# A change to a kernel

A Trainium2 kernel in Tile. Each change is traced through the code before it is run; then its result is given, and at the end why.

## The inputs

From the reference program:

~~~python
D_MODEL = 2048
BATCH = 1
SEQ = 256
DEPTH = 2
N_A = DEPTH // 2
N_B = DEPTH - N_A
EPS = 1e-6
D_FF = 4 * D_MODEL
GLA_HEADS = 4
GLA_DK = (D_MODEL // 2) // GLA_HEADS
GLA_DV = D_MODEL // GLA_HEADS
GLA_GATE_RANK = 16
GLA_GATE_TAU = 16.0
GLA_CHUNK = 64
GLA_QK = GLA_HEADS * GLA_DK
GLA_VV = GLA_HEADS * GLA_DV
GLA_IN = 2 * GLA_QK + 2 * GLA_VV + GLA_GATE_RANK
SWA_HEAD_DIM = 64
SWA_Q_HEADS = D_MODEL // SWA_HEAD_DIM
SWA_KV_HEADS = SWA_Q_HEADS // 8
SWA_GROUP = SWA_Q_HEADS // SWA_KV_HEADS
SWA_WINDOW = 128
SWA_BLOCK = 128
kernel_name = "yoco_gla_swa_sink_hybrid"
_drawn_inputs = setup_inputs
def setup_inputs(seed: int = 0) -> dict:
    key = jax.random.key(seed)
    ks = jax.random.split(key, 20)
    n = jax.random.normal
    f = jnp.float32
    D = D_MODEL
    kvw = SWA_KV_HEADS * SWA_HEAD_DIM
    return {
        "x": n(ks[0], (BATCH, SEQ, D), f),
        "norm_mix": 1.0 + 0.02 * n(ks[1], (DEPTH, D), f),
        "norm_mlp": 1.0 + 0.02 * n(ks[2], (DEPTH, D), f),
        "mlp_w1": n(ks[3], (DEPTH, D, D_FF), f) * D ** -0.5,
        "mlp_w2": n(ks[4], (DEPTH, D_FF, D), f) * D_FF ** -0.5,
        "a_w_in": n(ks[5], (N_A, D, GLA_IN), f) * D ** -0.5,
        "a_w_g2": n(ks[6], (N_A, GLA_GATE_RANK, GLA_QK), f) * GLA_GATE_RANK ** -0.5,
        "a_b_g": 0.1 * n(ks[7], (N_A, GLA_QK), f),
        "a_g_o": 1.0 + 0.02 * n(ks[8], (N_A, GLA_DV), f),
        "a_w_o": n(ks[9], (N_A, GLA_VV, D), f) * GLA_VV ** -0.5,
        "kv_norm": 1.0 + 0.02 * n(ks[10], (D,), f),
        "kv_w_k": n(ks[11], (D, kvw), f) * D ** -0.5,
        "kv_w_v": n(ks[12], (D, kvw), f) * D ** -0.5,
        "kv_g_k": 1.0 + 0.02 * n(ks[13], (SWA_HEAD_DIM,), f),
        "b_w_q": n(ks[14], (N_B, D, SWA_Q_HEADS * SWA_HEAD_DIM), f) * D ** -0.5,
        "b_g_q": 1.0 + 0.02 * n(ks[15], (N_B, SWA_HEAD_DIM), f),
        "b_sinks": 0.5 * n(ks[16], (N_B, SWA_Q_HEADS), f),
        "b_w_o": n(ks[17], (N_B, SWA_Q_HEADS * SWA_HEAD_DIM, D), f) * D ** -0.5,
    }
def setup_inputs(seed=0):
    import zlib
    import numpy as np
    out = dict(_drawn_inputs(seed))
    spreads = {}
    factors = {'a_g_o': 5.132, 'kv_norm': 8.0, 'kv_g_k': 8.0, 'b_g_q': 8.0, 'b_sinks': 34.54}
    for name, (base, spread) in spreads.items():
        noise = np.random.default_rng([zlib.crc32(name.encode()), seed]).standard_normal(out[name].shape)
        drawn = base * np.exp(spread * noise) if base else spread * noise
        out[name] = __import__('jax').numpy.asarray(drawn.astype(out[name].dtype))
    for name, factor in factors.items():
        out[name] = (out[name] * factor).astype(out[name].dtype)
    return out
~~~

## The kernel

This version passes the check below.

~~~python
from contextlib import ExitStack
import concourse.bass as bass
import concourse.tile as tile
from concourse import mybir
from concourse.masks import make_identity
from concourse._compat import with_exitstack
F32 = mybir.dt.float32
F32R = mybir.dt.float32r
I32 = mybir.dt.int32
AF = mybir.ActivationFunctionType
ALU = mybir.AluOpType
AX = mybir.AxisListType
PSUM = bass.MemoryType.PSUM
P = 128
T = 256
NT = T // P
D = 2048
KT = D // P
C = 512
NC4 = D // C
FF = 8192
EPS = 1e-6
H = 4
DK = 256
DV = 512
RANK = 16
TAU = 16.0
GLR0 = 6144
LEVELS = (64, 32, 16, 8, 4, 2, 1)
HD = 64
GRP = 8
NEG = -3.0e38
WS = 3
WHL = 2
WPRI = 100
LV = 2
MX = 2
SQ = (2, 3)
SA = (3, 5)
SB = (7, 9)
SC = (9, 11)
@with_exitstack
def yoco_kernel(ctx: ExitStack, tc: tile.TileContext, x, norm_mix, norm_mlp, mlp_w1, mlp_w2, a_w_in, a_w_g2, a_b_g,
                a_g_o, a_w_o, kv_norm, kv_w_k, kv_w_v, kv_g_k, b_w_q, b_g_q, b_sinks, b_w_o, out):
    nc = tc.nc
    x = x[0]
    out = out[0]
    const = ctx.enter_context(tc.tile_pool(name="const", bufs=1))
    xp = ctx.enter_context(tc.tile_pool(name="xp", bufs=1))
    actp = ctx.enter_context(tc.tile_pool(name="actp", bufs=8))
    wp = ctx.enter_context(tc.tile_pool(name="wp", bufs=2))
    sm = ctx.enter_context(tc.tile_pool(name="sm", bufs=2))
    psA = ctx.enter_context(tc.tile_pool(name="psA", bufs=4, space=PSUM))
    psT = ctx.enter_context(tc.tile_pool(name="psT", bufs=2, space=PSUM))
    psM = ctx.enter_context(tc.tile_pool(name="psM", bufs=2, space=PSUM))
    due, now = {}, [0]
    def later(n, fn):
        due.setdefault(now[0] + n, []).append(fn)
    def tick():
        now[0] += 1
        for fn in due.pop(now[0], ()):
            fn()
    def mm(o, l, r, start=True, stop=True, **kw):
        nc.tensor.matmul(o, lhsT=l, rhs=r, start=start, stop=stop, **kw)
    xn = []
    for c in range(NC4):
        xn.append(actp.tile([P, NT, C], F32, name="xn", tag="ah" if c % 2 else "al"))
        nc.scalar.dma_start(out=xn[c], in_=x[:, c * C:(c + 1) * C].rearrange("(t p) n -> p t n", p=P))
    ident = const.tile([P, P], F32, name="ident")
    make_identity(nc, ident)
    identr = const.tile([P, P], F32R, name="identr")
    nc.vector.tensor_copy(out=identr, in_=ident)
    ones = const.tile([P, P], F32, name="ones")
    nc.gpsimd.memset(ones, 1.0)
    graw = const.tile([80, P], F32, name="graw")
    for i, src in enumerate((norm_mix[0], norm_mlp[0], norm_mix[1], norm_mlp[1], kv_norm)):
        nc.gpsimd.dma_start(out=graw[16 * i:16 * (i + 1), :], in_=src.rearrange("(k p) -> k p", p=P))
    gT = const.tile([P, 80], F32, name="gT")
    gps = psM.tile([P, C], F32, name="gps", tag="ms")
    nc.tensor.transpose(out=gps[:, :80], in_=graw, identity=ident[:80, :80])
    nc.vector.tensor_copy(out=gT, in_=gps[:, :80])
    G_MIX0, G_MLP0, G_MIX1, G_MLP1, G_KV = (16 * i for i in range(5))
    mhalf = const.tile([P, 8], F32, name="mhalf")
    nc.gpsimd.memset(mhalf, -0.5)
    def split_w(parts, step=4):
        ws = wp.tile([P, 4, C], F32, name="ws", tag="ws", bufs=WS)
        wh = wp.tile([P, 4, C], F32R, name="wh", tag="wh", bufs=WHL)
        wl = wp.tile([P, 4, C], F32R, name="wl", tag="wl", bufs=WHL)
        with tc.high_priority(offset=WPRI):
            for k in range(0, 4, step):
                ks = slice(k, k + step)
                o = 0
                for ap in parts:
                    n = ap.shape[1]
                    nc.sync.dma_start(out=ws[:, ks, o:o + n],
                                      in_=ap[k * P:(k + step) * P].rearrange("(k p) n -> p k n", p=P))
                    o += n
                nc.scalar.copy(out=wh[:, ks, :o], in_=ws[:, ks, :o])
                nc.vector.tensor_sub(out=wl[:, ks, :o], in0=ws[:, ks, :o], in1=wh.bitcast(F32)[:, ks, :o])
        return wh, wl
    def piece(w, col, n=C):
        return lambda kq: [w[kq * C:(kq + 1) * C, col:col + n]]
    def gemm_mov(src, act, evac, first=None, step=4):
        accs = []
        def run(kq):
            if kq == 0:
                accs.extend(psA.tile([P, C], F32, name="acc", tag="acc") for _ in range(NT))
                if first:
                    for t in range(NT):
                        first(t, accs[t])
            wh, wl = split_w(src(kq), step)
            ah, al = act[kq]
            for k in range(4):
                for t in range(NT):
                    tt = slice(t * P, (t + 1) * P)
                    st, sp = not first and kq == 0 and k == 0, kq == 3 and k == 3
                    mm(accs[t], ah[:, k, tt], wh[:, k], st, False, skip_group_check=True)
                    mm(accs[t], ah[:, k, tt], wl[:, k], False, False, skip_group_check=True)
                    mm(accs[t], al[:, k, tt], wh[:, k], False, sp, skip_group_check=True)
                if k == 1:
                    tick()
            if kq == 3:
                for t in range(NT):
                    evac(t, accs[t])
            tick()
        return run
    def gemm_sta(src, act, evac, widths=(P, P, P, P), step=4):
        nf = len(widths)
        accs = []
        def run(kq):
            if kq == 0:
                accs.extend(psA.tile([P, 2, T], F32, name="acc", tag="acc") for _ in range((nf + 1) // 2))
            wh, wl = split_w(src(kq), step)
            ah, al = act[kq]
            for k in range(4):
                for f in range(nf):
                    st, sp = kq == 0 and k == 0 and f % 2 == 0, kq == 3 and k == 3
                    o = accs[f // 2][:widths[f], f % 2, :]
                    fs = slice(f * P, f * P + widths[f])
                    mm(o, wh[:, k, fs], ah[:, k], st, False, skip_group_check=True)
                    mm(o, wl[:, k, fs], ah[:, k], False, False, skip_group_check=True)
                    mm(o, wh[:, k, fs], al[:, k], False, sp, skip_group_check=True)
                if k == 1:
                    tick()
            if kq == 3:
                for b, acc in enumerate(accs):
                    evac(b, acc)
            tick()
        return run
    def go_all(run):
        for kq in range(4):
            run(kq)
    def new_act():
        return (actp.tile([P, 4, T], F32R, name="ah", tag="ah"), actp.tile([P, 4, T], F32R, name="al", tag="al"))
    def scaled(act, kt, src, gcol):
        ah, al = act
        nc.scalar.activation(out=ah[:, kt], in_=src, func=AF.Copy, scale=gcol)
        nc.vector.scalar_tensor_tensor(out=al[:, kt], in0=src, scalar=gcol, in1=ah.bitcast(F32)[:, kt], op0=ALU.mult,
                                       op1=ALU.subtract)
    def rsqrt(o, v, src, mul, n):
        nc.vector.tensor_scalar(out=v, in0=src, scalar1=mul, scalar2=EPS, op0=ALU.mult, op1=ALU.add)
        nc.gpsimd.tensor_tensor(out=o, in0=v, in1=mhalf[:, :n], op=ALU.pow)
    def new_ss():
        return sm.tile([P, 2, T], F32, name="ss", tag="ss")
    def add_ss(ss, xt, init):
        if init:
            nc.gpsimd.tensor_mul(out=ss, in0=xt, in1=xt)
            return
        sq = sm.tile([P, 2, T], F32, name="sq", tag="sq")
        nc.gpsimd.tensor_mul(out=sq, in0=xt, in1=xt)
        nc.gpsimd.tensor_add(out=ss, in0=ss, in1=sq)
    def rstd_of(r, ss):
        ps = psM.tile([P, C], F32, name="rps", tag="ms")
        for t in range(NT):
            for j in range(2):
                mm(ps[:, t:t + 1], ss[:, j, t * P:(t + 1) * P], ones[:, 0:1], j == 0, j == 1)
        v = sm.tile([P, NT], F32, name="rv", tag="rv")
        rsqrt(r, v, ps[:, :NT], 1.0 / D, NT)
    def along(rb, r):
        ps = psM.tile([P, C], F32, name="rps", tag="ms")
        for t in range(NT):
            rw = sm.tile([P, P], F32, name="rw", tag="rw")
            nc.vector.tensor_scalar(out=rw, in0=ones, scalar1=r[:, t:t + 1], scalar2=None, op0=ALU.mult)
            mm(ps[:, t * P:(t + 1) * P], rw, ident)
        nc.scalar.copy(out=rb, in_=ps[:, :T])
    def twice(rb):
        return rb.rearrange("p (o n) -> p o n", o=1).broadcast_to([P, 2, T])
    xt = [xp.tile([P, 4, T], F32, name=f"xt{c}") for c in range(NC4)]
    ssq = sm.tile([P, NT, NC4], F32, name="ssq", tag="ssq", bufs=1)
    act0 = []
    for c in range(NC4):
        act0.append(new_act())
        for kk in range(2):
            tp = psT.tile([P, 2, T], F32, name="tp", tag="tp")
            for k in range(2):
                for t in range(NT):
                    kt = 2 * kk + k
                    nc.tensor.transpose(out=tp[:, k, t * P:(t + 1) * P], in_=xn[c][:, t, kt * P:(kt + 1) * P],
                                        identity=ident)
            for k in range(2):
                kt = 2 * kk + k
                scaled(act0[c], kt, tp[:, k], gT[:, G_MIX0 + c * 4 + kt:G_MIX0 + c * 4 + kt + 1])
            nc.vector.tensor_copy(out=xt[c][:, 2 * kk:2 * kk + 2], in_=tp)
    for c in range(NC4):
        for t in range(NT):
            junk = sm.tile([P, C], F32, name="junk", tag="junk", bufs=1)
            nc.scalar.activation(out=junk, in_=xn[c][:, t], func=AF.Square, accum_out=ssq[:, t, c:c + 1])
    sst = sm.tile([P, NT], F32, name="sst", tag="sst", bufs=1)
    nc.vector.tensor_reduce(out=sst, in_=ssq, axis=AX.X, op=ALU.add)
    rstd = sm.tile([P, NT], F32, name="rstd", tag="rstd")
    rsqrt(rstd, sst, sst, 1.0 / D, NT)
    rb = sm.tile([P, T], F32, name="rb", tag="rb")
    later(6, lambda: along(rb, rstd))
    rb2 = twice(rb)
    ga = ExitStack()
    gp = ga.enter_context(tc.tile_pool(name="gp", bufs=1))
    g2 = ga.enter_context(tc.tile_pool(name="g2", bufs=2))
    cum = gp.tile([P, P], F32, name="cum")
    nc.gpsimd.memset(cum, 1.0 / TAU)
    nc.gpsimd.affine_select(out=cum, in_=cum, compare_op=ALU.is_ge, fill=0.0, base=0, pattern=[[1, P]],
                            channel_multiplier=-1)
    masks = {}
    for s in LEVELS:
        nb = P // (2 * s)
        m = gp.tile([P, nb, s], F32, name=f"mask{s}")
        nc.gpsimd.memset(m, 1.0)
        nc.gpsimd.affine_select(out=m, in_=m, compare_op=ALU.is_ge, fill=0.0, base=0, pattern=[[-2 * s, nb], [0, s]],
                                channel_multiplier=1)
        nc.gpsimd.affine_select(out=m, in_=m, compare_op=ALU.is_ge, fill=0.0, base=s - 1,
                                pattern=[[2 * s, nb], [0, s]], channel_multiplier=-1)
        masks[s] = m
    go = gp.tile([P, DV], F32, name="go")
    nc.gpsimd.dma_start(out=go, in_=a_g_o[0].rearrange("(o n) -> o n", o=1).broadcast_to([P, DV]))
    wg2 = gp.tile([P, 1024], F32, name="wg2")
    nc.gpsimd.dma_start(out=wg2[96:112, :], in_=a_w_g2[0])
    nc.gpsimd.dma_start(out=wg2[112:113, :], in_=a_b_g)
    zin = gp.tile([P, T], F32, name="zin")
    nc.gpsimd.memset(zin[96:128, :], 1.0)
    def evac_glr(b, acc):
        nc.vector.tensor_mul(out=zin[96:112, :], in0=acc[96:112, 0, :], in1=rb[96:112, :])
    la = [actp.tile([P, 1024], F32, name="la", tag="ah") for _ in range(NT)]
    bT, qT, kTt = ([actp.tile([P, 4, NT, P], F32, name=n, tag=tag) for _ in range(2)]
                   for n, tag in (("bT", "ah"), ("qT", "al"), ("kTt", "al")))
    AT = gp.tile([P, 3, H, P], F32, name="AT")
    nc.gpsimd.memset(AT, 0.0)
    def gate(t, hh):
        cs = slice(hh * C, (hh + 1) * C)
        zp = psM.tile([P, C], F32, name="zp", tag="ms")
        mm(zp, zin[96:113, t * P:(t + 1) * P], wg2[96:113, cs])
        e = g2.tile([P, C], F32, name="e", tag="e")
        nc.scalar.activation(out=e, in_=zp, func=AF.Abs)
        nc.scalar.activation(out=e, in_=e, func=AF.Exp, scale=-1.0)
        nc.scalar.activation(out=e, in_=e, func=AF.Ln, bias=1.0)
        nc.vector.scalar_tensor_tensor(out=la[t][:, cs], in0=zp, scalar=0.0, in1=e, op0=ALU.min, op1=ALU.subtract)
    def cumsum(c2):
        bp = psM.tile([P, 2, NT, P], F32, name="bp", tag="ms")
        for j in range(2):
            for t in range(NT):
                mm(bp[:, j, t, :], la[t][:, (2 * c2 + j) * P:(2 * c2 + j + 1) * P], cum)
        nc.scalar.copy(out=bT[c2 // 2][:, 2 * (c2 % 2):2 * (c2 % 2) + 2], in_=bp)
    def level(s, hp):
        nb = P // (2 * s)
        def v(a):
            return a[hp].rearrange("p c t (b n) -> p (c t b) n", n=2 * s)
        m = g2.tile([P, 4, NT, P], F32, name="mlev", tag="mlev")
        mv = m.rearrange("p c t (b n) -> p (c t b) n", n=2 * s)
        b, q, k = v(bT), v(qT), v(kTt)
        n = 4 * NT * nb
        ref = b[:, :, s - 1:s].broadcast_to([P, n, s])
        nc.vector.tensor_sub(out=mv[:, :, s:], in0=b[:, :, s:], in1=ref)
        if s > 1:
            nc.gpsimd.tensor_sub(out=mv[:, :, :s], in0=ref, in1=b[:, :, :s])
            nc.scalar.activation(out=m, in_=m, func=AF.Exp)
            nc.gpsimd.tensor_mul(out=mv[:, :, :s], in0=mv[:, :, :s], in1=k[:, :, :s])
        else:
            nc.scalar.activation(out=mv[:, :, s:], in_=mv[:, :, s:], func=AF.Exp)
            nc.gpsimd.tensor_copy(out=mv[:, :, :s], in_=k[:, :, :s])
        nc.vector.tensor_mul(out=mv[:, :, s:], in0=mv[:, :, s:], in1=q[:, :, s:])
        later(LV, lambda: level_gram(s, hp, m))
    def level_gram(s, hp, m):
        nb = P // (2 * s)
        gp_ = psM.tile([P, NT, 2, nb, s], F32, name="gram", tag="ms")
        for t in range(NT):
            for h in range(2):
                for d in range(2):
                    rhs = m[:, 2 * h + d, t, :].rearrange("p (b n) -> p b n", n=2 * s)[:, :, s:]
                    mm(gp_[:, t, h], m[:, 2 * h + d, t, :], rhs, d == 0, d == 1)
        for t in range(NT):
            dst = AT[:, t, 2 * hp:2 * hp + 2, :].rearrange("p h (b n) -> p h b n", n=2 * s)[:, :, :, s:]
            mk = masks[s].rearrange("p (o b) n -> p o b n", o=1).broadcast_to([P, 2, nb, s]).bitcast(I32)
            nc.vector.copy_predicated(out=dst, mask=mk, data=gp_[:, t])
    def diag(hp):
        gp_ = psM.tile([P, NT, 2, P], F32, name="gram", tag="ms")
        for t in range(NT):
            for h in range(2):
                for d in range(2):
                    mm(gp_[:, t, h], kTt[hp][:, 2 * h + d, t], qT[hp][:, 2 * h + d, t], d == 0, d == 1)
        mk = ident.rearrange("p (o n) -> p o n", o=1).broadcast_to([P, 2, P]).bitcast(I32)
        for t in range(NT):
            nc.vector.copy_predicated(out=AT[:, t, 2 * hp:2 * hp + 2], mask=mk, data=gp_[:, t])
    def cross(hp):
        b, q, k = bT[hp], qT[hp], kTt[hp]
        m = g2.tile([P, 4, NT, P], F32, name="mlev", tag="mlev")
        ref = b[:, :, 0, P - 1:P].broadcast_to([P, 4, P])
        nc.vector.tensor_sub(out=m[:, :, 0], in0=ref, in1=b[:, :, 0])
        nc.scalar.activation(out=m[:, :, 0], in_=m[:, :, 0], func=AF.Exp)
        nc.scalar.activation(out=m[:, :, 1], in_=b[:, :, 1], func=AF.Exp)
        nc.gpsimd.tensor_mul(out=m[:, :, 0], in0=m[:, :, 0], in1=k[:, :, 0])
        nc.vector.tensor_mul(out=m[:, :, 1], in0=m[:, :, 1], in1=q[:, :, 1])
        def gram():
            gp_ = psM.tile([P, 2, P], F32, name="gram", tag="ms")
            for h in range(2):
                for d in range(2):
                    mm(gp_[:, h], m[:, 2 * h + d, 0], m[:, 2 * h + d, 1], d == 0, d == 1)
            nc.scalar.copy(out=AT[:, 2, 2 * hp:2 * hp + 2], in_=gp_)
        later(LV, gram)
    w_in = a_w_in[0]
    go_all(gemm_sta(piece(w_in, GLR0 - 96, 112), act0, evac_glr, widths=(112,), step=1))
    for hh in range(2):
        for t in range(NT):
            later(1 + 2 * hh + t, lambda t=t, hh=hh: gate(t, hh))
    for c2 in range(4):
        later(8 + c2, lambda c2=c2: cumsum(c2))
    for c in range(2):
        def evac_k(b, acc, c=c):
            o = kTt[c][:, 2 * b:2 * b + 2].rearrange("p c t n -> p c (t n)")
            nc.vector.tensor_mul(out=o, in0=acc, in1=rb2)
        def evac_q(b, acc, c=c):
            o = qT[c][:, 2 * b:2 * b + 2].rearrange("p c t n -> p c (t n)")
            nc.vector.scalar_tensor_tensor(out=o, in0=acc, scalar=DK ** -0.5, in1=rb2, op0=ALU.mult, op1=ALU.mult)
        go_all(gemm_sta(piece(w_in, 1024 + c * C), act0, evac_k))
        go_all(gemm_sta(piece(w_in, c * C), act0, evac_q))
        later(2, lambda c=c: diag(c))
        for i, s in enumerate(LEVELS):
            later(1 + 2 * i, lambda s=s, c=c: level(s, c))
        later(1 + 2 * len(LEVELS), lambda c=c: cross(c))
    vs, gs = {}, {}
    def mix(h, t, act):
        op = psM.tile([P, DV], F32, name="op", tag="ms")
        if t == 0:
            mm(op, AT[:, 0, h], vs[h, 0])
        else:
            mm(op, AT[:, 2, h], vs[h, 0], True, False)
            mm(op, AT[:, 1, h], vs[h, 1], False, True)
        junk = sm.tile([P, C], F32, name="junk", tag="junk", bufs=1)
        ov = sm.tile([P, 2], F32, name="ov", tag="ov")
        nc.scalar.activation(out=junk, in_=op, func=AF.Square, accum_out=ov[:, 0:1])
        rsqrt(ov[:, 1:2], ov[:, 0:1], ov[:, 0:1], 1.0 / DV, 1)
        og = g2.tile([P, DV], F32, name="og", tag="og")
        nc.vector.scalar_tensor_tensor(out=og, in0=op, scalar=ov[:, 1:2], in1=gs[h, t], op0=ALU.mult, op1=ALU.mult)
        oh = g2.tile([P, DV], F32R, name="oh", tag="oh")
        ol = g2.tile([P, DV], F32R, name="ol", tag="ol")
        nc.scalar.copy(out=oh, in_=og)
        nc.gpsimd.tensor_sub(out=ol, in0=og, in1=oh.bitcast(F32))
        def flip():
            tt = slice(t * P, (t + 1) * P)
            for src, dst in ((oh, act[0]), (ol, act[1])):
                tp = psT.tile([P, 4, P], F32R, name="tp", tag="tp")
                for k in range(4):
                    nc.tensor.transpose(out=tp[:, k, :], in_=src[:, k * P:(k + 1) * P], identity=identr)
                nc.scalar.copy(out=dst[:, :, tt], in_=tp.bitcast(F32))
        later(MX, flip)
    acto = [None] * H
    def mix_head(h, t):
        if t == 0:
            acto[h] = new_act()
        mix(h, t, acto[h])
    for h in range(H):
        def evac_v(t, acc, h=h):
            v = g2.tile([P, DV], F32, name="v", tag="v", bufs=4)
            nc.scalar.activation(out=v, in_=acc, func=AF.Copy, scale=rstd[:, t:t + 1])
            vs[h, t] = v
        def evac_r(t, acc, h=h):
            g = g2.tile([P, DV], F32, name="g", tag="g", bufs=4)
            nc.scalar.activation(out=g, in_=acc, func=AF.Silu, scale=rstd[:, t:t + 1])
            nc.gpsimd.tensor_mul(out=g, in0=g, in1=go)
            gs[h, t] = g
        go_all(gemm_mov(piece(w_in, 2048 + h * C), act0, evac_v))
        go_all(gemm_mov(piece(w_in, 4096 + h * C), act0, evac_r))
        for t in range(NT):
            later(2 + t, lambda h=h, t=t: mix_head(h, t))
    def finish(ss, acts, gains, c, b):
        add_ss(ss, xt[c][:, 2 * b:2 * b + 2], c == 0 and b == 0)
        for a, g in zip(acts, gains):
            if b == 0:
                a.append(new_act())
            for kt in range(2 * b, 2 * b + 2):
                scaled(a[c], kt, xt[c][:, kt], gT[:, g + c * 4 + kt:g + c * 4 + kt + 1])
    def residual(w, act, gains):
        ss = new_ss()
        acts = [[] for _ in gains]
        def gemm(c):
            def evac(b, acc):
                xs = xt[c][:, 2 * b:2 * b + 2]
                nc.vector.tensor_add(out=xs, in0=acc, in1=xs)
                finish(ss, acts, gains, c, b)
            return gemm_sta(piece(w, c * C), act, evac)
        runs = [gemm(c) for c in range(NC4)]
        for c, kq in ((0, 0), (0, 1), (0, 2), (1, 0), (1, 1), (1, 2)):
            runs[c](kq)
        assert not due
        for c, kq in ((0, 3), (1, 3)):
            runs[c](kq)
        for c in (2, 3):
            go_all(runs[c])
        return acts, ss
    (actm,), ss = residual(a_w_o[0], acto, (G_MLP0,))
    ga.close()
    def mlp(w1, w2, act, ss, gains):
        mx = ExitStack()
        mp = mx.enter_context(tc.tile_pool(name="mp", bufs=2))
        r = sm.tile([P, NT], F32, name="rstd", tag="rstd")
        rb = sm.tile([P, T], F32, name="rb", tag="rb")
        later(2, lambda: rstd_of(r, ss))
        later(4, lambda: along(rb, r))
        rb2 = twice(rb)
        nss = new_ss() if gains else None
        acts = [[] for _ in gains]
        ys = {}
        for g in range(4):
            us = []
            for c in range(NC4):
                u = new_act()
                us.append(u)
                def evac_u(b, acc, u=u):
                    ah, al = u
                    bs = slice(2 * b, 2 * b + 2)
                    m = mp.tile([P, 2, T], F32, name="m", tag="m")
                    m2 = mp.tile([P, 2, T], F32, name="m2", tag="m2")
                    nc.scalar.activation(out=m, in_=acc, func=AF.Relu)
                    nc.gpsimd.tensor_mul(out=m, in0=m, in1=rb2)
                    nc.scalar.activation(out=ah[:, bs], in_=m, func=AF.Square)
                    nc.gpsimd.tensor_mul(out=m2, in0=m, in1=m)
                    nc.vector.tensor_sub(out=al[:, bs], in0=m2, in1=ah.bitcast(F32)[:, bs])
                go_all(gemm_sta(piece(w1, g * D + c * C), act, evac_u))
            for c in range(NC4):
                if gains:
                    def evac_x(b, acc, c=c):
                        xs = xt[c][:, 2 * b:2 * b + 2]
                        nc.vector.tensor_add(out=xs, in0=acc, in1=xs)
                        if g == 3:
                            finish(nss, acts, gains, c, b)
                    go_all(gemm_sta(piece(w2[g * D:(g + 1) * D], c * C), us, evac_x))
                else:
                    def add_x(t, acc, c=c):
                        for k in range(4):
                            mm(acc[:, k * P:(k + 1) * P], xt[c][:, k, t * P:(t + 1) * P], ident, k == 0, False,
                               skip_group_check=True)
                    def evac_y(t, acc, c=c):
                        if g == 0:
                            ys[c, t] = mp.tile([P, C], F32, name="y", tag="y", bufs=8)
                            nc.scalar.copy(out=ys[c, t], in_=acc)
                            return
                        nc.vector.tensor_add(out=ys[c, t], in0=acc, in1=ys[c, t])
                        if g == 3:
                            nc.sync.dma_start(out=out[t * P:(t + 1) * P, c * C:(c + 1) * C], in_=ys[c, t])
                    go_all(gemm_mov(piece(w2[g * D:(g + 1) * D], c * C), us, evac_y, add_x if g == 0 else None))
        mx.close()
        return acts, nss
    (actk, actq), ss = mlp(mlp_w1[0], mlp_w2[0], actm, ss, (G_KV, G_MIX1))
    rstd = sm.tile([P, NT], F32, name="rstd", tag="rstd")
    later(2, lambda: rstd_of(rstd, ss))
    sa = ExitStack()
    sp = sa.enter_context(tc.tile_pool(name="sp", bufs=1))
    s2 = sa.enter_context(tc.tile_pool(name="s2", bufs=2))
    own = sp.tile([P, P], F32, name="own")
    nc.gpsimd.memset(own, 1.0)
    nc.gpsimd.affine_select(out=own, in_=own, compare_op=ALU.is_ge, fill=0.0, base=0, pattern=[[-1, P]],
                            channel_multiplier=1)
    bias0 = sp.tile([P, P], F32, name="bias0")
    nc.gpsimd.memset(bias0, 0.0)
    nc.gpsimd.affine_select(out=bias0, in_=bias0, compare_op=ALU.is_ge, fill=NEG, base=0, pattern=[[-1, P]],
                            channel_multiplier=1)
    ownT = sp.tile([P, P], F32, name="ownT")
    nc.gpsimd.memset(ownT, 1.0)
    nc.gpsimd.affine_select(out=ownT, in_=ownT, compare_op=ALU.is_ge, fill=0.0, base=0, pattern=[[1, P]],
                            channel_multiplier=-1)
    prevT = sp.tile([P, P], F32, name="prevT")
    nc.gpsimd.tensor_sub(out=prevT, in0=ones, in1=ownT)
    sink = sp.tile([P, 32], F32, name="sink")
    nc.gpsimd.dma_start(out=sink, in_=b_sinks.broadcast_to([P, 32]))
    gk = sp.tile([P, 2, HD], F32, name="gk")
    nc.gpsimd.dma_start(out=gk[:, 0], in_=kv_g_k.rearrange("(o n) -> o n", o=1).broadcast_to([P, HD]))
    nc.gpsimd.dma_start(out=gk[:, 1], in_=b_g_q.broadcast_to([P, HD]))
    gkq = sp.tile([P, 1, HD], F32, name="gkq")
    nc.vector.scalar_tensor_tensor(out=gkq[:, 0], in0=gk[:, 0], scalar=HD ** -0.5, in1=gk[:, 1], op0=ALU.mult,
                                   op1=ALU.mult)
    def rows(m, n):
        return m.rearrange("p (o n) -> p o n", o=1).broadcast_to([P, n, P])
    kh = sp.tile([P, 4, NT, P], F32R, name="kh")
    kl = sp.tile([P, 4, NT, P], F32R, name="kl")
    vv = sp.tile([P, NT, 4, HD], F32, name="vv")
    def head_norm(acc, n, t):
        sq = s2.tile([P, n, HD], F32, name="hsq", tag="hsq", bufs=1)
        nc.scalar.activation(out=sq, in_=acc, func=AF.Square, scale=rstd[:, t:t + 1])
        hv = s2.tile([P, 2, 8], F32, name="hv", tag="hv")
        nc.vector.tensor_reduce(out=hv[:, 0, :n], in_=sq, axis=AX.X, op=ALU.add)
        rsqrt(hv[:, 1, :n], hv[:, 0, :n], hv[:, 0, :n], 1.0 / HD, n)
        return hv[:, 1:2, :n].rearrange("p o n -> p n o").broadcast_to([P, n, HD])
    def flip(src, n, dst):
        for i in range(0, n, 4):
            tp = psT.tile([P, 4, P], F32R, name="tp", tag="tp")
            for j in range(4):
                nc.tensor.transpose(out=tp[:, j, :], in_=src(i + j), identity=identr)
            nc.scalar.copy(out=dst(i), in_=tp.bitcast(F32))
    def evac_kv(t, acc):
        a = acc.rearrange("p (h d) -> p h d", d=HD)
        rq = head_norm(a[:, 0:4], 4, t)
        kn = s2.tile([P, 4, 1, HD], F32, name="kn", tag="kn")
        nc.vector.scalar_tensor_tensor(out=kn[:, :, 0], in0=a[:, 0:4], scalar=rstd[:, t:t + 1], in1=rq, op0=ALU.mult,
                                       op1=ALU.mult)
        nc.scalar.activation(out=vv[:, t], in_=a[:, 4:8], func=AF.Copy, scale=rstd[:, t:t + 1])
        nc.vector.tensor_mul(out=kn[:, :, 0], in0=kn[:, :, 0], in1=gkq.broadcast_to([P, 4, HD]))
        khl = s2.tile([P, 2, 4, 2, HD], F32R, name="khl", tag="qhl")
        kn2 = kn.broadcast_to([P, 4, 2, HD])
        nc.scalar.copy(out=khl[:, 0], in_=kn2)
        nc.vector.tensor_sub(out=khl[:, 1], in0=kn2, in1=khl.bitcast(F32)[:, 0])
        later(2 + t, lambda: flip(lambda i: khl[:, i // 4, i % 4].rearrange("p a d -> p (a d)"), 8,
                                  lambda i: (kh, kl)[i // 4][:, :, t]))
    go_all(gemm_mov(lambda kq: [kv_w_k[kq * C:(kq + 1) * C, :], kv_w_v[kq * C:(kq + 1) * C, :]], actk, evac_kv))
    acta = [None] * 4
    qTs = {}
    def evac_q2(g):
        def evac(t, acc):
            a = acc.rearrange("p (h d) -> p h d", d=HD)
            rq = head_norm(a, 8, t)
            qn = s2.tile([P, 8, HD], F32, name="qn", tag="qn")
            nc.vector.scalar_tensor_tensor(out=qn, in0=a, scalar=rstd[:, t:t + 1], in1=rq, op0=ALU.mult, op1=ALU.mult)
            qhl = s2.tile([P, 8, 2, HD], F32R, name="qhl", tag="qhl")
            nc.scalar.copy(out=qhl[:, :, 0], in_=qn)
            nc.gpsimd.tensor_sub(out=qhl[:, :, 1], in0=qn, in1=qhl.bitcast(F32)[:, :, 0])
            q = s2.tile([P, 8, P], F32R, name="qTt", tag="qTt")
            later(SQ[t], lambda: flip(lambda i: qhl[:, i].rearrange("p a d -> p (a d)"), 8, lambda i: q[:, i:i + 4]))
            qTs[g, t] = q
        return evac
    def scores(g, t, sc):
        q = qTs[g, t]
        n = 4 if t == 0 else 2
        for i in range(0, 8, n):
            ps = psM.tile([P, n, t + 1, P], F32, name="sps", tag="ms")
            for j in range(n):
                o = ps[:, j].rearrange("p w n -> p (w n)")
                for kk, (st, sp_) in ((kh, (True, False)), (kl, (False, True))):
                    mm(o, q[:, i + j], kk[:, g, :t + 1].rearrange("p w n -> p (w n)"), st, sp_)
            d = sc[:, i:i + n]
            if t == 0:
                nc.vector.tensor_add(out=d, in0=ps[:, :, 0], in1=rows(bias0, n))
            else:
                nc.scalar.copy(out=d, in_=ps[:, :, 0])
                nc.vector.copy_predicated(out=d, mask=rows(own, n).bitcast(I32), data=ps[:, :, 1])
    def softmax(g, t, sc):
        sk = sink[:, 8 * g:8 * g + 8]
        st = s2.tile([P, 4, 8], F32, name="st", tag="st")
        nmx, es, su, rd = (st[:, i] for i in range(4))
        nc.vector.tensor_reduce(out=nmx, in_=sc, axis=AX.X, op=ALU.max)
        nc.vector.tensor_max(out=nmx, in0=nmx, in1=sk)
        nc.vector.tensor_sub(out=es, in0=sk, in1=nmx)
        nc.vector.tensor_scalar(out=nmx, in0=nmx, scalar1=-1.0, scalar2=None, op0=ALU.mult)
        nc.scalar.activation(out=es, in_=es, func=AF.Exp)
        for h in range(8):
            nc.scalar.activation(out=sc[:, h], in_=sc[:, h], func=AF.Exp, bias=nmx[:, h:h + 1],
                                 accum_out=su[:, h:h + 1])
        nc.vector.tensor_add(out=rd, in0=su, in1=es)
        nc.vector.reciprocal(out=rd, in_=rd)
        nc.gpsimd.tensor_mul(out=sc, in0=sc, in1=st[:, 3].rearrange("p (b o) -> p b o", o=1).broadcast_to([P, 8, P]))
    def masked(t, sc):
        scp = sc.rearrange("p (a f) n -> p f a n", f=2)
        pos = []
        for f in range(2):
            tp = psT.tile([P, 4, P], F32, name="tp", tag="tp")
            for p in range(4):
                nc.tensor.transpose(out=tp[:, p, :], in_=scp[:, f, p], identity=ident)
            po = s2.tile([P, 4, P], F32, name="po", tag="po")
            if t == 0:
                nc.scalar.copy(out=po, in_=tp)
                pos.append(((po, 0),))
            else:
                pv = s2.tile([P, 4, P], F32, name="pv", tag="pv")
                for o, m in ((po, ownT), (pv, prevT)):
                    nc.vector.tensor_mul(out=o, in0=tp, in1=rows(m, 4))
                pos.append(((po, 1), (pv, 0)))
        return pos
    def weighted(g, t, pos):
        if acta[g] is None:
            acta[g] = new_act()
        ah, al = acta[g]
        ops = psM.tile([P, 4, P], F32, name="ops", tag="ms")
        for f in range(2):
            for i, (p, w) in enumerate(pos[f]):
                mm(ops[f * HD:(f + 1) * HD], vv[:, w, g], p, i == 0, i == t)
        tt = slice(t * P, (t + 1) * P)
        nc.scalar.copy(out=ah[:, :, tt], in_=ops)
        nc.vector.tensor_sub(out=al[:, :, tt], in0=ops, in1=ah.bitcast(F32)[:, :, tt])
    def attend(g):
        sc, pos = {}, {}
        def a(t):
            sc[t] = s2.tile([P, 8, P], F32, name="sc", tag="sc")
            scores(g, t, sc[t])
            softmax(g, t, sc[t])
        def b(t):
            pos[t] = masked(t, sc[t])
        for t in range(NT):
            later(SA[t], lambda t=t: a(t))
            later(SB[t], lambda t=t: b(t))
            later(SC[t], lambda t=t: weighted(g, t, pos[t]))
    for g in range(4):
        go_all(gemm_mov(piece(b_w_q[0], g * C), actq, evac_q2(g)))
        attend(g)
    (actm,), ss = residual(b_w_o[0], acta, (G_MLP1,))
    sa.close()
    mlp(mlp_w1[1], mlp_w2[1], actm, ss, ())
_INS = ["x", "norm_mix", "norm_mlp", "mlp_w1", "mlp_w2", "a_w_in", "a_w_g2", "a_b_g", "a_g_o", "a_w_o", "kv_norm",
        "kv_w_k", "kv_w_v", "kv_g_k", "b_w_q", "b_g_q", "b_sinks", "b_w_o"]
_OUTS = [((1, 256, 2048), "float32")]
def kernel(**inputs):
    import numpy as _np
    import concourse.bacc as _bacc
    import concourse.tile as _tile
    from concourse import mybir as _mybir
    from concourse.bass_utils import run_bass_kernel_spmd as _run
    nc = _bacc.Bacc("TRN2", target_bir_lowering=False, num_devices=1)
    arrays, args = {}, []
    for name in _INS:
        a = _np.ascontiguousarray(inputs[name])
        arrays[f"in_{name}_dram"] = a
        args.append(nc.dram_tensor(f"in_{name}_dram", a.shape, _mybir.dt.from_np(a.dtype), kind="ExternalInput").ap())
    for i, (shape, dtype) in enumerate(_OUTS):
        dt = _mybir.dt.from_np(_np.dtype(dtype))
        args.append(nc.dram_tensor(f"out_{i}_dram", shape, dt, kind="ExternalOutput").ap())
    with _tile.TileContext(nc) as tc:
        yoco_kernel(tc, *args)
    r = _run(nc, [arrays], core_ids=[0])
    got = tuple(r.results[0][f"out_{i}_dram"] for i in range(len(_OUTS)))
    return got[0]
~~~

## The check

Each version is built for the chip and then run in the instruction-level simulator with its race detector on. The run must end, and the outputs must be finite and agree with the reference within bounds. A version can fail by a data race, a semaphore race, a deadlock, NaN or inf, wrong values, a read of memory that it has not written, or a refusal by the build. The simulator fills memory that was never written with NaN and refuses most reads of bytes that still belong to an earlier tile. Tile gives a tile its slot at its first write; tiles of one tag take their slots in the order in which the code first writes them, while other ready work may be reordered; a deadlock over slots is found when the kernel is built.

## Change 1, to the kernel above

~~~diff
--- before.py
+++ after.py
@@ -33,12 +33,13 @@
 WS = 3
 WHL = 2
 WPRI = 100
+SPL = 2
 LV = 2
 MX = 2
-SQ = (2, 3)
-SA = (3, 5)
-SB = (7, 9)
-SC = (9, 11)
+SQ = (3, 4)
+SA = (4, 6)
+SB = (8, 10)
+SC = (10, 11)
 @with_exitstack
 def yoco_kernel(ctx: ExitStack, tc: tile.TileContext, x, norm_mix, norm_mlp, mlp_w1, mlp_w2, a_w_in, a_w_g2, a_b_g,
                 a_g_o, a_w_o, kv_norm, kv_w_k, kv_w_v, kv_g_k, b_w_q, b_g_q, b_sinks, b_w_o, out):
@@ -62,10 +63,6 @@
             fn()
     def mm(o, l, r, start=True, stop=True, **kw):
         nc.tensor.matmul(o, lhsT=l, rhs=r, start=start, stop=stop, **kw)
-    xn = []
-    for c in range(NC4):
-        xn.append(actp.tile([P, NT, C], F32, name="xn", tag="ah" if c % 2 else "al"))
-        nc.scalar.dma_start(out=xn[c], in_=x[:, c * C:(c + 1) * C].rearrange("(t p) n -> p t n", p=P))
     ident = const.tile([P, P], F32, name="ident")
     make_identity(nc, ident)
     identr = const.tile([P, P], F32R, name="identr")
@@ -73,13 +70,14 @@
     ones = const.tile([P, P], F32, name="ones")
     nc.gpsimd.memset(ones, 1.0)
     graw = const.tile([80, P], F32, name="graw")
-    for i, src in enumerate((norm_mix[0], norm_mlp[0], norm_mix[1], norm_mlp[1], kv_norm)):
-        nc.gpsimd.dma_start(out=graw[16 * i:16 * (i + 1), :], in_=src.rearrange("(k p) -> k p", p=P))
+    nc.scalar.dma_start(out=graw[0:32, :], in_=norm_mix.rearrange("l (k p) -> (l k) p", p=P))
+    nc.scalar.dma_start(out=graw[32:64, :], in_=norm_mlp.rearrange("l (k p) -> (l k) p", p=P))
+    nc.scalar.dma_start(out=graw[64:80, :], in_=kv_norm.rearrange("(k p) -> k p", p=P))
     gT = const.tile([P, 80], F32, name="gT")
     gps = psM.tile([P, C], F32, name="gps", tag="ms")
     nc.tensor.transpose(out=gps[:, :80], in_=graw, identity=ident[:80, :80])
     nc.vector.tensor_copy(out=gT, in_=gps[:, :80])
-    G_MIX0, G_MLP0, G_MIX1, G_MLP1, G_KV = (16 * i for i in range(5))
+    G_MIX0, G_MIX1, G_MLP0, G_MLP1, G_KV = (16 * i for i in range(5))
     mhalf = const.tile([P, 8], F32, name="mhalf")
     nc.gpsimd.memset(mhalf, -0.5)
     def split_w(parts, step=4):
@@ -95,8 +93,10 @@
                     nc.sync.dma_start(out=ws[:, ks, o:o + n],
                                       in_=ap[k * P:(k + step) * P].rearrange("(k p) n -> p k n", p=P))
                     o += n
-                nc.scalar.copy(out=wh[:, ks, :o], in_=ws[:, ks, :o])
-                nc.vector.tensor_sub(out=wl[:, ks, :o], in0=ws[:, ks, :o], in1=wh.bitcast(F32)[:, ks, :o])
+                for j in range(k, k + step, min(step, SPL)):
+                    js = slice(j, j + min(step, SPL))
+                    nc.scalar.copy(out=wh[:, js, :o], in_=ws[:, js, :o])
+                    nc.vector.tensor_sub(out=wl[:, js, :o], in0=ws[:, js, :o], in1=wh.bitcast(F32)[:, js, :o])
         return wh, wl
     def piece(w, col, n=C):
         return lambda kq: [w[kq * C:(kq + 1) * C, col:col + n]]
@@ -119,10 +119,10 @@
                     mm(accs[t], al[:, k, tt], wh[:, k], False, sp, skip_group_check=True)
                 if k == 1:
                     tick()
+            tick()
             if kq == 3:
                 for t in range(NT):
                     evac(t, accs[t])
-            tick()
         return run
     def gemm_sta(src, act, evac, widths=(P, P, P, P), step=4):
         nf = len(widths)
@@ -142,10 +142,10 @@
                     mm(o, wh[:, k, fs], al[:, k], False, sp, skip_group_check=True)
                 if k == 1:
                     tick()
+            tick()
             if kq == 3:
                 for b, acc in enumerate(accs):
                     evac(b, acc)
-            tick()
         return run
     def go_all(run):
         for kq in range(4):
@@ -188,30 +188,32 @@
     xt = [xp.tile([P, 4, T], F32, name=f"xt{c}") for c in range(NC4)]
     ssq = sm.tile([P, NT, NC4], F32, name="ssq", tag="ssq", bufs=1)
     act0 = []
-    for c in range(NC4):
+    def load_x(c):
+        xn = actp.tile([P, NT, C], F32, name="xn", tag="ah" if c % 2 else "al")
+        nc.sync.dma_start(out=xn, in_=x[:, c * C:(c + 1) * C].rearrange("(t p) n -> p t n", p=P))
         act0.append(new_act())
         for kk in range(2):
             tp = psT.tile([P, 2, T], F32, name="tp", tag="tp")
             for k in range(2):
                 for t in range(NT):
                     kt = 2 * kk + k
-                    nc.tensor.transpose(out=tp[:, k, t * P:(t + 1) * P], in_=xn[c][:, t, kt * P:(kt + 1) * P],
+                    nc.tensor.transpose(out=tp[:, k, t * P:(t + 1) * P], in_=xn[:, t, kt * P:(kt + 1) * P],
                                         identity=ident)
             for k in range(2):
                 kt = 2 * kk + k
                 scaled(act0[c], kt, tp[:, k], gT[:, G_MIX0 + c * 4 + kt:G_MIX0 + c * 4 + kt + 1])
             nc.vector.tensor_copy(out=xt[c][:, 2 * kk:2 * kk + 2], in_=tp)
-    for c in range(NC4):
         for t in range(NT):
             junk = sm.tile([P, C], F32, name="junk", tag="junk", bufs=1)
-            nc.scalar.activation(out=junk, in_=xn[c][:, t], func=AF.Square, accum_out=ssq[:, t, c:c + 1])
-    sst = sm.tile([P, NT], F32, name="sst", tag="sst", bufs=1)
-    nc.vector.tensor_reduce(out=sst, in_=ssq, axis=AX.X, op=ALU.add)
+            nc.scalar.activation(out=junk, in_=xn[:, t], func=AF.Square, accum_out=ssq[:, t, c:c + 1])
     rstd = sm.tile([P, NT], F32, name="rstd", tag="rstd")
-    rsqrt(rstd, sst, sst, 1.0 / D, NT)
     rb = sm.tile([P, T], F32, name="rb", tag="rb")
-    later(6, lambda: along(rb, rstd))
     rb2 = twice(rb)
+    def rstd_x():
+        sst = sm.tile([P, NT], F32, name="sst", tag="sst", bufs=1)
+        nc.vector.tensor_reduce(out=sst, in_=ssq, axis=AX.X, op=ALU.add)
+        rsqrt(rstd, sst, sst, 1.0 / D, NT)
+        later(2, lambda: along(rb, rstd))
     ga = ExitStack()
     gp = ga.enter_context(tc.tile_pool(name="gp", bufs=1))
     g2 = ga.enter_context(tc.tile_pool(name="g2", bufs=2))
@@ -315,25 +317,38 @@
             nc.scalar.copy(out=AT[:, 2, 2 * hp:2 * hp + 2], in_=gp_)
         later(LV, gram)
     w_in = a_w_in[0]
-    go_all(gemm_sta(piece(w_in, GLR0 - 96, 112), act0, evac_glr, widths=(112,), step=1))
+    def gemm_k(c, step=4):
+        def evac_k(b, acc):
+            o = kTt[c][:, 2 * b:2 * b + 2].rearrange("p c t n -> p c (t n)")
+            nc.vector.tensor_mul(out=o, in0=acc, in1=rb2)
+        return gemm_sta(piece(w_in, 1024 + c * C), act0, evac_k, step=step)
+    def gemm_q(c):
+        def evac_q(b, acc):
+            o = qT[c][:, 2 * b:2 * b + 2].rearrange("p c t n -> p c (t n)")
+            nc.vector.scalar_tensor_tensor(out=o, in0=acc, scalar=DK ** -0.5, in1=rb2, op0=ALU.mult, op1=ALU.mult)
+        return gemm_sta(piece(w_in, c * C), act0, evac_q)
+    def levels(hp):
+        later(2, lambda: diag(hp))
+        for i, s in enumerate(LEVELS):
+            later(1 + 2 * i, lambda s=s: level(s, hp))
+        later(1 + 2 * len(LEVELS), lambda: cross(hp))
+    run = gemm_k(0, step=1)
+    for c in range(NC4):
+        load_x(c)
+        if c == NC4 - 1:
+            rstd_x()
+        run(c)
+    go_all(gemm_sta(piece(w_in, GLR0 - 96, 112), act0, evac_glr, widths=(112,)))
     for hh in range(2):
         for t in range(NT):
             later(1 + 2 * hh + t, lambda t=t, hh=hh: gate(t, hh))
     for c2 in range(4):
-        later(8 + c2, lambda c2=c2: cumsum(c2))
-    for c in range(2):
-        def evac_k(b, acc, c=c):
-            o = kTt[c][:, 2 * b:2 * b + 2].rearrange("p c t n -> p c (t n)")
-            nc.vector.tensor_mul(out=o, in0=acc, in1=rb2)
-        def evac_q(b, acc, c=c):
-            o = qT[c][:, 2 * b:2 * b + 2].rearrange("p c t n -> p c (t n)")
-            nc.vector.scalar_tensor_tensor(out=o, in0=acc, scalar=DK ** -0.5, in1=rb2, op0=ALU.mult, op1=ALU.mult)
-        go_all(gemm_sta(piece(w_in, 1024 + c * C), act0, evac_k))
-        go_all(gemm_sta(piece(w_in, c * C), act0, evac_q))
-        later(2, lambda c=c: diag(c))
-        for i, s in enumerate(LEVELS):
-            later(1 + 2 * i, lambda s=s, c=c: level(s, c))
-        later(1 + 2 * len(LEVELS), lambda c=c: cross(c))
+        later(7 + c2 + c2 // 2, lambda c2=c2: cumsum(c2))
+    go_all(gemm_q(0))
+    levels(0)
+    go_all(gemm_k(1))
+    go_all(gemm_q(1))
+    levels(1)
     vs, gs = {}, {}
     def mix(h, t, act):
         op = psM.tile([P, DV], F32, name="op", tag="ms")
~~~

### Trace

1. Hunks in order.
 - Constants: `SPL = 2` is added; `SQ`, `SA`, `SB`, `SC` become (3,4), (4,6), (8,10), (10,11).
 - The early `xn` list and its four scalar-queue loads go (tags `ah`, `al`).
 - `graw` is loaded by three scalar-queue DMAs, and the `G_*` columns are renumbered.
 - `split_w` cuts the copy and subtract into parts of at most two k.
 - In `gemm_mov` and `gemm_sta` the closing `tick()` moves ahead of `evac`.
 - `load_x(c)` replaces the two x loops; `rstd_x()` takes the reduction and registers `along` with `later(2)`.
 - The k, q and gate-rank gemms are reordered: k(0) fed by `load_x`, then the gate-rank gemm with step 4, q(0), `levels(0)`, k(1), q(1), `levels(1)`. Cumsum delays change.

2. Gains. Does each column hold the right vector? `norm_mix` is [2,2048]; "l (k p) -> (l k) p" has strides 2048 and 128, and 16·128 = 2048, so l and k merge into one row step. Rows 0-15 are mix0, 16-31 mix1, 32-47 mlp0, 48-63 mlp1, 64-79 kv. `G_MIX0, G_MIX1, G_MLP0, G_MLP1, G_KV` are 0, 16, 32, 48, 64, which agrees. All 80 rows are written before the transpose.

3. `split_w`. With step 4, k = 0 only, and j takes 0 and 2, so `js` is 0:2 and 2:4. With step 1, `min(step, SPL)` is 1 and j = k. Every k of `wh` and `wl` is covered. For the gate-rank gemm with step 4, o = 112 and the matmul reads `fs` 0:112, which is exactly what was written.

4. Does `rb` have a writer before `evac_k` reads it? The loop runs `load_x(0)`, run(0), and so on. Each run ticks twice, so after run(2) `now` is 6. `rstd_x()` registers `along` for 8. Run(3) ticks to 7 at k == 1 and to 8 after the k loop, where `along(rb, rstd)` is emitted; only then does `if kq == 3` call `evac`. The moved tick is what makes this hold. `ssq` has all eight columns by then, because `load_x(3)` precedes `rstd_x()`.

5. `run(c)` indexes `act[kq]` with kq = c, and `act0.append(new_act())` happens in `load_x(c)` just before. At c = 0, `act0` has one entry and index 0 is read; at c = 3 it has four. The list is shared by reference, so later gemms see all four. Each `act0[c]` is filled for kt 0..3 by the kk and k loops. `xt[c]` gets 0:2 and 2:4.

6. Slots of `al` (8). First writes in order: xn0, act0, act1, xn2, act2, act3 (6), kTt0 (7), qT0 (8), then kTt1 and qT1. The ninth and tenth need xn0 and xn2, whose readers are the transposes and Squares of `load_x`, emitted long before. For `ah`: act0, xn1, act1, act2, xn3, act3, la0, la1 make 8; bT0 and bT1 need xn1 and xn3, likewise released. Does it matter that `la` and `bT` call `tile()` before the xn tiles? The slot is taken at the first write, so no.

7. `acto` then needs slots of `al` while act0 (4), kTt (2) and qT (2) fill all 8. `levels(0)` registers `cross(0)` 15 ticks later, inside q(1); after it kTt[0] and qT[0] have no reader. With N1 the tick at `levels(1)`, `cross(1)` is at N1+15 and its gram at N1+17. Head 0's v and r gemms take 16 ticks, so `mix_head(0,0)` is at N1+18, with its flip at N1+20. Two slots are free, then four; `AT` is complete too.

8. Gate chain. Let G be the tick after the gate-rank gemm. Gates run at G+1 to G+4. Cumsum delays 7 + c2 + c2//2 are 7, 8, 10, 11. q(0) ends at G+8, and `levels(0)` registers level(64) at G+9, diag at G+10. Level for hp 0 reads `bT[0]`, which c2 = 0 and 1 write at G+7 and G+8. `bT[1]` is complete at G+11, and `levels(1)` begins after G+24. `qT[0]` is evacuated after the G+8 tick but before `levels(0)` is registered.

9. `mlev` has 2 buffers. At G+11 level(32) takes the second and level_gram(64) ends the first; at G+13 level(16) reuses the first, then gram(32) runs. At N1+1 the cross gram, registered earlier, precedes level(64,1). No cycle appears.

10. Attention. Let N be the tick after a q gemm; evac now registers at N. Flips fall at N+3 and N+4, a(0) at N+4, a(1) at N+6. a(0) needs only q for t = 0, flipped at N+3; at N+4 the flip for t = 1 was appended first anyway. b(0) is at N+8, b(1) at N+10, weighted(0) at N+10, weighted(1) at N+11. At N+10 the append order is weighted(0) then b(1): the two `po` slots are read before b(1) rewrites them. At N+11 weighted(1) precedes the next group's first flip. `sc`, `qTt` and `qhl` (2 each) are next written at N+12, N+11 and N+8, after their last readers at N+10, N+6 and N+4.

11. The key flips fall at M+2 and M+3 after the kv gemm, and the first scores are at M+12, so `kh` and `kl` are written. `khl` shares tag `qhl`; its next writer is at M+8.

12. `residual` asserts `not due` after six runs, 12 ticks. The last entry is N+11, so it is empty. Does `acta[2]` exist when run (0,2) reads it? Group 2's N is 8 lower, so its weighted calls are at N+2 and N+3; run (0,2) starts at N+4. `acta[3]` is read after N+12. For the first residual, flips end at N+5.

13. Moving evac after the tick elsewhere: `mlp` puts `rstd_of` at 2 and `along` at 4, while evac_u comes after tick 8. v and g tiles (4 buffers) are read at +2 and +3, while the next head writes v at +8. `psA` is used by no ticked function, so the two accumulators held through the tick block nothing; residual's two open gemms hold exactly four.

14. Closures: `gemm_k(c)` and `gemm_q(c)` bind c as a parameter, and `levels` binds s by default argument and hp by parameter. `rstd` is rebound only after the first `mlp`, when `rstd_x` and its `along` have run. The x loads share the sync queue with the priority weight loads, but `ws`, `wh` and `wl` writes wait only on earlier matmuls, which need earlier `load_x` calls; no loop closes.

15. Weighing: no fault was found. The riskiest access is `evac_k` of k(0) reading `rb`, closed by the `tick()` now before `if kq == 3`, which emits `along` at tick 8. The next tightest is `due` at N+11 against 12 ticks. The forecast is a pass.

Verdict before the run: it passes the check (chance of passing: 90 in 100).

### Result

The version passed the check.

## Why change 1 passed

A near version read memory that it had not written, or went out of bounds:

~~~text
RuntimeError: Attempt to read data for sbuf tensor rb_104 (id: 18) accessed memory that's uninitialized
~~~

From that version to this one:

~~~diff
--- before.py
+++ after.py
@@ -37,8 +37,8 @@
 LV = 2
 MX = 2
-SQ = (2, 3)
-SA = (3, 5)
-SB = (7, 9)
-SC = (9, 11)
+SQ = (3, 4)
+SA = (4, 6)
+SB = (8, 10)
+SC = (10, 11)
 @with_exitstack
 def yoco_kernel(ctx: ExitStack, tc: tile.TileContext, x, norm_mix, norm_mlp, mlp_w1, mlp_w2, a_w_in, a_w_g2, a_b_g,
@@ -120,8 +120,8 @@
                 if k == 1:
                     tick()
+            tick()
             if kq == 3:
                 for t in range(NT):
                     evac(t, accs[t])
-            tick()
         return run
     def gemm_sta(src, act, evac, widths=(P, P, P, P), step=4):
@@ -143,8 +143,8 @@
                 if k == 1:
                     tick()
+            tick()
             if kq == 3:
                 for b, acc in enumerate(accs):
                     evac(b, acc)
-            tick()
         return run
     def go_all(run):
@@ -214,5 +214,5 @@
         nc.vector.tensor_reduce(out=sst, in_=ssq, axis=AX.X, op=ALU.add)
         rsqrt(rstd, sst, sst, 1.0 / D, NT)
-        later(1, lambda: along(rb, rstd))
+        later(2, lambda: along(rb, rstd))
     ga = ExitStack()
     gp = ga.enter_context(tc.tile_pool(name="gp", bufs=1))
@@ -337,5 +337,5 @@
         load_x(c)
         if c == NC4 - 1:
-            later(1, rstd_x)
+            rstd_x()
         run(c)
     go_all(gemm_sta(piece(w_in, GLR0 - 96, 112), act0, evac_glr, widths=(112,)))
~~~

The weakest place is `rb`. The first GEMM, `gemm_k(0, step=1)`, now runs while x is still loading, and its `evac_k` multiplies by `rb2`, a view of `rb`. The only writer is `along`, emitted from `tick()`.

Runs 0 to 2 tick six times. `rstd_x()` is then called directly at 6, and `later(2, lambda: along(rb, rstd))` falls due at 8. Run 3 ticks to 7 at `k == 1` and to 8 in the `tick()` that now stands before `if kq == 3`. So `along` is emitted before `evac_k`.

The near version used `later(1, rstd_x)` and then `later(1, lambda: along(rb, rstd))`: due at 7, then 8 as well. Its second tick came after `evac`, so the read of `rb` was emitted before its writer. The message names `rb_104` as uninitialized; the reader is likely `evac_k`'s `tensor_mul`.

The rule comes from the code and the message: a view read in emission order before its writer gets no dependency on that writer. The tick's place decides. The edits to `rstd_x` and to the delay of `along` leave `along` due at 8; without the moved tick they would still fail (not run).

On a chip. No chip run of this version is shown, and a pass in the simulator leaves that open.

The trace in hindsight. The forecast was right, and step 4 decided it: ticks 6, 7 and 8 recount correctly, and it names the moved tick as what makes the order hold. The near run confirms that point.

Step 14 is false in "`ws`, `wh` and `wl` writes wait only on earlier matmuls". A `ws` slot is freed by its readers, `nc.scalar.copy` and `nc.vector.tensor_sub`, and the writes of `wh` and `wl` also wait for the `ws` DMA. Only the reuse of `wh` and `wl` slots waits on matmuls. Its conclusion of no cycle still stands.

The pass shows that the slots of steps 6 and 7 close no deadlock and that the `not due` assertion of step 12 holds in the build.

To carry over. When a GEMM's evacuation reads a tile that a delayed callback writes, count the ticks and check that the tick which emits the writer stands before the evacuation in the code, not merely in the same trip.
